# A change to a kernel

A Trainium2 kernel in raw Bass. Each change is traced through the code before it is run; then its result is given, and at the end why.

## The inputs

From the reference program:

~~~python
D_MODEL = 1024
BATCH = 1
SEQ = 256
DEPTH = 1
DEC_BATCH = 8
DEC_SEQ = 1
PAST_LEN = 2048
PAGE_SIZE = 128
N_HEADS = 16
QK_NOPE = 64
QK_ROPE = 32
QK_DIM = QK_NOPE + QK_ROPE
V_HEAD = 64
Q_LORA = 384
KV_LORA = 256
ROPE_THETA = 10000.0
CONV_CH = 1024
CONV_WIDTH = 31
CONV_BUF = CONV_WIDTH - 1
D_FF = 2816
N_BRANCH = 2
N_MOD = 9
Q_BLOCK = 128
EPS = 1e-6
IN_COLS = Q_LORA + KV_LORA + QK_ROPE + 2 * CONV_CH + N_BRANCH * D_MODEL
kernel_name = 'hybrid_mla_conformer_conv_macaron_step'
~~~

The reference program's inputs, by name, type and shape:

~~~text
x_prompt: float32 [1, 256, 1024]
x_sample: float32 [8, 1, 1024]
c_prompt: float32 [1, 1024]
c_sample: float32 [8, 1024]
cache_kv_latent: float32 [160, 128, 256]
cache_k_rope: float32 [160, 128, 32]
state_conv: float32 [8, 30, 1024]
page_table: int32 [8, 16]
w_ada: float32 [1024, 9216]
b_ada: float32 [9216]
g_norm_ffn1: float32 [1024]
w_ffn1_in: float32 [1024, 5632]
w_ffn1_out: float32 [2816, 1024]
g_norm_mix: float32 [1024]
w_in: float32 [1024, 4768]
g_q_lat: float32 [384]
w_uq: float32 [384, 16, 96]
g_q_head: float32 [96]
g_kv_lat: float32 [256]
w_uk: float32 [256, 16, 64]
w_uv: float32 [256, 16, 64]
g_k_head: float32 [96]
w_attn_out: float32 [16, 64, 1024]
w_dw: float32 [31, 1024]
b_dw: float32 [1024]
g_conv_norm: float32 [1024]
b_conv_norm: float32 [1024]
w_conv_out: float32 [1024, 1024]
w_out: float32 [1024, 1024]
g_norm_ffn2: float32 [1024]
w_ffn2_in: float32 [1024, 5632]
w_ffn2_out: float32 [2816, 1024]
~~~

## The kernel

This version passes the check below. Parts that the changes do not touch are left out, as marked.

~~~python
from contextlib import ExitStack
import numpy as np
import concourse.bass as bass
from concourse import mybir
F32 = mybir.dt.float32
F32R = mybir.dt.float32r
I32 = mybir.dt.int32
ALU = mybir.AluOpType
ACT = mybir.ActivationFunctionType
AX_X = mybir.AxisListType.X
ds = bass.ds
P = 128
D = 1024
KT = D // P
SEQ = 256
NB = 8
T = SEQ + NB
# ... lines 18 to 20 left out
NOPE, ROPE, VH = 64, 32, 64
QK = NOPE + ROPE
QL, KL = 384, 256
LAT = QL + KL + ROPE
LT = (QL + KL) // P
FF = 2816
FT = FF // P
CW = 31
# ... lines 29 to 32 left out
NMOD = 9
NS = 1 + NB
# ... lines 35 to 37 left out
SLOT = 1024
# ... lines 39 to 41 left out
GLU_BANKS = ((4, 6), (4, 6), (0, 2), (2, 6))
LAT_BANK = 0
UQ_BANKS = ((2, 3, 4), (5, 6, 7), (0, 1, 2))
V_BANKS = (6, 0)
# ... lines 46 to 55 stand in the diff
SF1, CF1, GF1, SM, CM, GM, SF2, CF2, GF2 = range(NMOD)
V_ADA, V_G1, V_GM, V_G2, V_BDW, V_GCN, V_BCN, V_GQH, V_GKH, V_N = 0, 72, 80, 88, 96, 104, 112, 120, 121, 122
# ... lines 58 to 66 stand in the diff
TAPS_FIRST = (2, 3, 3, 0, 2, 3, 0, 3, 3, 0, 3, 3, 0, 2, 2, 2)
GATE_PAGES = (3, 6, 9, 12)
GATE_BANKS = (2, 6, 4, 6, 4, 6, 4, 6)
OUT_KTS = [(0, 4), (4, 8), (8, 12), (12, 16), (16, 19), (19, 22)]
def constants():
    c = np.zeros((P, C_N), np.float32)
# ... lines 73 to 76 left out
    half = ROPE // 2
    inv = np.float32(10000.0) ** (-np.arange(half, dtype=np.float32) / np.float32(half))
# ... lines 79 to 90 left out
        self.eng, self.sem, self.n, self.i, self.step = eng, sem, 0, None, 0
    def done(self, ins):
        ins.then_inc(self.sem, 1)
        self.n += 1
    def value(self):
        return self.n if self.i is None else self.i * self.step + self.n
    def wait(self):
        self.eng.wait_ge(self.sem, self.value())
# ... lines 99 to 103 left out
def decoder_layer(nc, x, out):
    ctx = ExitStack()
    with ctx:
        def sem(name):
            return ctx.enter_context(nc.semaphore(name))
        base = [1152]
# ... lines 110 to 119 left out
        wH = sb("wH", [P, 4, SLOT], F32R)
        wL = sb("wL", [P, 4, SLOT], F32R)
        uH = sb("uH", [P, KT, T], F32R)
        uL = sb("uL", [P, KT, T], F32R)
        h = sb("h", [P, KT, T])
        u = sb("u", [P, KT, T])
        const = sb("const", [P, C_N])
        ones = sb("ones", [P, P])
        epsc = sb("epsc", [P, 1])
        vecT = sb("vecT", [P, V_N])
        gbc = sb("gbc", [P, B_N])
        mod = sb("mod", [P, NMOD * KT, NS])
        amod = sb("amod", [P, 3, KT, NS])
        wdw = sb("wdw", [P, KT, CW])
        rs = sb("rs", [P, T])
        rinv = sb("rinv", [P, T])
# ... lines 136 to 140 left out
        ident = const[:, C_ID:C_ID + P]
# ... lines 142 to 156 left out
        Z = W + 25088
        zbuf = sb("zbuf", [P, KT, CW - 1 + T], at=Z)
# ... lines 159 to 164 left out
        vrow = sb("vrow", [P, P], at=o); o += 512
        dwrow = sb("dwrow", [CW, D], at=o); o += 4096
        xrow = sb("xrow", [P, 2, D], at=o); o += 8192
        xsrow = sb("xsrow", [NB, D], at=o); o += 4096
        grow = sb("grow", [1, B_N], at=o); o += 3328
# ... lines 170 to 208 left out
        S = sb("S", [P, 2, NPG + 1, H], at=o + 4096)
# ... lines 210 to 244 left out
        warm = sb("warm", [P, 1], at=o)
        junk = u[:, :, :].rearrange("p a b -> p (a b)")
        KEYS = [[(0, 336, 0, 0), (336, 656, 1, H), (656, 1040, 2, H)],
                [(16, 400, 0, 0), (400, 720, 1, 0), (720, 1056, 2, 0)]]
        SQUARES = [[(0, 2, H, 320, 0), (2, 3, H, 384, 640)], [(0, 1, 0, 384, 0), (1, 3, 0, 320, 384)]]
# ... lines 250 to 255 stand in the diff
        vec_ps, gain_ps, x_ps, st_ps = map(sem, ["vec_ps", "gain_ps", "x_ps", "st_ps"])
        vec_sb, gain_sb, x_sb, st_sb = map(sem, ["vec_sb", "gain_sb", "x_sb", "st_sb"])
        wukh_done, wukl_done = sem("wukh_done"), sem("wukl_done")
        mod_turned = sem("mod_turned")
        qah_done = sem("qah_done")
        ada_in = [sem(f"ada_in{k}") for k in range(14)]
        ada_zero, ada_used, mod_done = sem("ada_zero"), sem("ada_used"), sem("mod_done")
# ... lines 263 to 266 left out
        w_hi, w_lo, w_used = sem("w_hi"), sem("w_lo"), sem("w_used")
        g_free = sem("g_free")
        sq_sum = sem("sq_sum")
        sq_done, ssq_ps, root_done, un_done, uh_done, u_ready = map(
            sem, ["sq_done", "ssq_ps", "root_done", "un_done", "uh_done", "u_ready"])
# ... lines 272 to 314 left out
        def wview(w):
            return w.rearrange("(k p) n -> p k n", p=P)
        @block.sync
        def _(sp):
# ... lines 319 to 327 stand in the diff
            def put(dst, src):
                sp.dma_start(dst, src).then_inc(written, 16)
                n_written[0] += 16
            sp.dma_start(const[:, C_ID:C_ID + P], x["const"][:, C_ID:C_ID + P]).then_inc(in_c, 16)
            sp.dma_start(crow[0:1, :], x["c_prompt"]).then_inc(in_c, 16)
            sp.dma_start(crow[1:NS, :], x["c_sample"]).then_inc(in_c, 16)
            sp.dma_start(xrow[:, :, :], x["x_prompt"].rearrange("o (t p) n -> p (o t) n", p=P)).then_inc(in_x, 16)
            sp.dma_start(xsrow[:, :], x["x_sample"].rearrange("b o n -> (b o) n")).then_inc(in_x, 16)
            def late_loads():
                sp.dma_start(table[:, :], x["page_table"].rearrange("b n -> (b n)").rearrange("(a n) -> a n", a=1)
                             ).then_inc(in_gain, 16)
                put(out["conv_state_sample"][:, 0:CW - 2, :], x["state_conv"][:, 1:CW - 1, :])
# ... lines 340 to 361 left out
            def ada_load(i, parts=range(4)):
                j, slot = ADA_ORDER[i], ADA_SLOT[i]
                if i in ADA_SLOT_FREE:
                    sp.wait_ge(ada_used, ADA_SLOT_FREE[i])
                for c in parts:
# ... lines 367 to 386 stand in the diff
                    late_loads()
                    lo_ = 7
                with sp.Fori(lo_, FT // 2) as j:
                    quad(j)
            def ffn_out(q0, w, between=()):
                v = wview(w)
                for n in range(24):
                    k0, k1 = OUT_KTS[n % 6]
                    col = 256 * (n // 6)
                    chunk(q0 + n // 4, n % 4, v[:, k0:k1, col:col + 256], k1 - k0, 256)
                    for i, c, after in between:
                        if after == n:
                            ada_load(i, (c,))
            def pair_stage(q0, v, col0, pairs):
                with sp.Fori(0, pairs // 2) as i:
                    for n in range(4):
                        col = col0 + 512 * i + 256 * (n // 2)
# ... lines 404 to 411 left out
            sp.wait_ge(w_used, 4 * Q_QKV)
            sp.dma_start(wukF[:, :, :], x["w_uk"].rearrange("(k p) h d -> p k (h d)", p=P)).then_inc(in_wuk, 16)
            def glu_quad(j):
                for k in range(4):
                    col = LAT + (1 - k // 2) * D + 256 * j
# ... lines 417 to 419 left out
            def query_chunk(n):
                k = (n + 2) % 4
                q = Q_UQV + (n + 2) // 4
                sp.wait_ge(w_lo, 4 * q + k - 3)
# ... lines 424 to 450 left out
            def gate_quad(i):
                for n in range(4):
                    col = gate_col + 512 * i + 256 * (n // 2)
                    chunk(Q_GATE + i, n, win[:, 4 * (n % 2):4 * (n % 2) + 4, ds(col, 256)], 4, 256)
            sp.wait_ge(w_lo, 4 * Q_GATE)
            ada_load(ADA_FFN)
            sp.wait_ge(w_used, 4 * Q_GATE)
# ... lines 458 to 464 left out
            sp.dma_start(out["conv_state_prompt"][0, :, :], zst[0:CW - 1, :]).then_inc(zst_out, 16)
            sp.dma_start(out["conv_state_sample"][:, CW - 2, :], zst[CW - 1:CW - 1 + NB, :]).then_inc(zst_out, 16)
            sp.wait_ge(in_gain, 80)
            first_pages(0, range(4))
            sp.wait_ge(ada_used, ADA_ATTN)
# ... lines 470 to 479 left out
            def square_stage(q, v, by_half, after):
                for n in range(8):
                    i, m, e = n // 4, n // 2 % 2, n % 2
                    half, m = (m, e) if by_half else (e, m)
                    col = 512 * i + 256 * m
# ... lines 485 to 490 left out
            sp.wait_ge(w_used, 4 * Q_CO)
# ... lines 492 to 494 left out
            for half in range(2):
                c = slice(512 * half, 512 * half + 512)
                for t, (t0, n) in ((0, TILES[0]), (2, TILES[2])) if half else enumerate(TILES):
                    sp.wait_ge(fin_sb, NT * half + min(t, NT - 1 - half) + 1)
# ... lines 499 to 503 left out
            sp.wait_ge(written, n_written[0])
            sp.wait_ge(zst_out, 32)
        @block.gpsimd
        def _(pool):
# ... lines 508 to 520 stand in the diff
            nc.gpsimd.memset(ktokS[:, :, NOPE:QK], 0.0)
            nc.gpsimd.memset(lqTn[:, :, :], 0.0)
            nc.gpsimd.memset(qbd[:, :, :, :], 0.0).then_inc(memz, 1)
            pool.wait_ge(pv_ps, H)
            nc.gpsimd.memset(S[:, :, NPG, :], NEG).then_inc(memz, 1)
            own = Own(pool, own_pool)
            g = nc.gpsimd
            def sample_rows(f_):
                ys, w = u[:, f_, SEQ:T], wdw[:, f_, :]
                own.done(g.tensor_tensor(ztmp[:, :, :], stbuf[:, f_, :, :],
                                         w[:, 0:CW - 1].unsqueeze(1).to_broadcast([P, NB, CW - 1]), ALU.mult))
                own.done(g.tensor_scalar(ys, zbuf[:, f_, CW - 1 + SEQ:CW - 1 + T], w[:, CW - 1:CW],
# ... lines 533 to 539 left out
            def conv_sum(f_):
# ... lines 541 to 543 left out
                else:
                    pool.wait_ge(ysum_done, f_)
                    g.tensor_tensor(ysum[:, :], ysum[:, :], u[:, f_, :], ALU.add).then_inc(ysum_done, 1)
            pool.wait_ge(st_sb, 4)
            sample_rows(0)
            for b in range(NB):
# ... lines 550 to 553 left out
                nc.gpsimd.tensor_tensor(krq[:, :, :], kr, kr, ALU.mult).then_inc(kr_sq, 1)
# ... lines 555 to 563 left out
            for kt in range(1, KT):
                pool.wait_ge(ysq_done, kt + 1)
                g.tensor_tensor(mrg[:, 0, :], mrg[:, 0, :], mrg[:, kt, :], ALU.add).then_inc(ysq_sum, 1)
# ... lines 567 to 569 left out
        def _(act):
            own = Own(act, own_act)
            f = nc.scalar.activation
            def ahead(q, k, width=SLOT):
                act.wait_ge(w_used, 4 * q + k + 1)
                hi(q + 1, k, width)
            def hi(q, k, width):
                act.wait_ge(w_in[k], 16 * q + 16)
                f(wH[:, k, 0:width], raw[:, k, 0:width], ACT.Copy).then_inc(w_hi, 1)
            act.wait_ge(memz, 1)
            for name, at in (("g_q_lat", B_GQL), ("g_kv_lat", B_GKL), ("g_q_head", B_GQH), ("g_k_head", B_GKH)):
                z = x[name].rearrange("(r n) -> r n", r=1)
                act.dma_start(grow[0:1, at:at + z.shape[1]], z).then_inc(in_gain, 16)
            for name, r in (("b_ada", V_ADA), ("g_norm_ffn1", V_G1), ("g_norm_mix", V_GM), ("g_norm_ffn2", V_G2),
                            ("b_dw", V_BDW), ("g_conv_norm", V_GCN), ("b_conv_norm", V_BCN)):
                z = x[name].rearrange("(r n) -> r n", n=P)
# ... lines 586 to 622 stand in the diff
            def gated_group(q, f0):
                def go(j, b):
                    for k in range(4):
                        ahead(q + j, k)
                    for m in range(2):
                        act.wait_ge(prod_done, f0 + 2 * j + m + 1)
                        f(sg[:, m, :], PS[:, b + 2 + m, 0:T], ACT.Silu).then_inc(sg_done, 1)
                    for m in range(2):
                        act.wait_ge(prod_done, f0 + 2 * j + m + 3)
                        f(aH[:, ds(2 * j + m, 1), :].rearrange("p o n -> p (o n)"), a32[:, m, :], ACT.Copy
                          ).then_inc(ah_done, 1)
                return go
            def ffn_in(q0, g0, f0):
                go = gated_group(q0, f0)
# ... lines 637 to 656 left out
            act.wait_ge(w_used, 4 * Q_QKV + 8)
# ... lines 658 to 670 left out
            f(ss6[:, :], ss6[:, :], ACT.Sqrt, bias=epsc[:, :]).then_inc(lat_root, 1)
# ... lines 672 to 676 left out
            def latent_hi():
                filled(act, "lat")
                f(latH[:, 3:5, 0:SEQ], PS[:, LAT_BANK, :].rearrange("p (a n) -> p a n", a=2), ACT.Copy).then_inc(latH_done, 1)
                f(latH[:, 0:2, 0:SEQ], PS[:, LAT_BANK + 1, :].rearrange("p (a n) -> p a n", a=2), ACT.Copy).then_inc(latH_done, 1)
# ... lines 681 to 683 left out
            def key_rows(t):
# ... lines 685 to 690 left out
                f(ktok[t][0:n, :, 0:NOPE], PS[0:n, 2 * t:2 * t + 2, :].rearrange("p a (h d) -> p (a h) d", d=NOPE),
                  ACT.Copy).then_inc(use_act, 1)
            def query_rows(p):
                act.wait_ge(w_used, 4 * Q_UQV + 2 * p + 4)
# ... lines 695 to 702 left out
            def head_root(i, n):
                z = hss[0:n, i, 0:H // 4 if i == NT else H]
                act.wait_ge(tok_root, 2 * i + 1)
                f(z, z, ACT.Sqrt, bias=epsc[0:n, :], scale=1.0 / QK).then_inc(tok_root, 1)
# ... lines 707 to 716 left out
            def by_head(name, dst, t, b, scale=1.0):
                filled(act, name)
                f(dst[:, :, 128 * t:128 * t + 128], PS[0:QK, b:b + 4, :].rearrange("p a (h n) -> p (a h) n", n=128),
                  ACT.Copy, scale=scale).then_inc(use_act, 1)
# ... lines 721 to 727 left out
            f(wukH, wukF[:, :, :], ACT.Copy).then_inc(wukh_done, 1)
# ... lines 729 to 745 left out
            act.wait_ge(w_used, 4 * Q_UQV + 2)
# ... lines 747 to 764 left out
            f(wukT[:, :, :].rearrange("p a b -> p (a b)"), PS[:, 4:8, :].rearrange("p a b -> p (a b)"),
              ACT.Copy).then_inc(use_act, 1)
# ... lines 767 to 818 left out
            def page_hi(pg, n):
# ... lines 820 to 823 left out
                f(kTH[:, n % 2, :], PS[:, 0, 0:KL], ACT.Copy).then_inc(kTH_done, 1)
            def page_sq(pg, n, s, b):
# ... lines 826 to 829 left out
                bank, c = SCORES[s]
# ... lines 831 to 836 left out
            def norm_roots(b, s):
                act.wait_ge(norm_sum, b + 1)
                f(nsum[:, s, :, :], nsum[:, s, :, :], ACT.Sqrt, bias=epsc[:, :], scale=1.0 / QK).then_inc(norm_root, 1)
# ... lines 840 to 866 left out
            def gate_columns(i):
                for k in range(2):
                    ahead(Q_GATE + i // 2, 2 * (i % 2) + k)
                f(sig[:, 2 * i:2 * i + 2, :], PS[:, GATE_BANKS[i]:GATE_BANKS[i] + 2, 0:T], ACT.Sigmoid).then_inc(g_free, 1)
# ... lines 871 to 884 left out
            f(oT[:, :, SEQ:T], PS[:, 1, 0:64].rearrange("p (f b) -> p f b", b=NB), ACT.Copy).then_inc(os_sb, 1)
# ... lines 886 to 888 left out
            for kt in range(KT):
                f(oH[:, kt, :], oT[:, kt, :], ACT.Copy).then_inc(oh_done, 1)
# ... lines 891 to 897 left out
            f(rs[:, :], PS[:, 3, 0:T], ACT.Sqrt, bias=epsc[:, :], scale=1.0 / D).then_inc(ysd_done, 1)
            gate_columns(6)
            gate_columns(7)
            def conv_gated(kt):
                act.wait_ge(yn_done, kt + 1)
                f(u[:, kt, :], u[:, kt, :], ACT.Silu, scale=vecT[:, V_GCN + kt:V_GCN + kt + 1],
                  bias=vecT[:, V_BCN + kt:V_BCN + kt + 1]).then_inc(ysilu_done, 1)
            conv_gated(0)
            for kt in range(KT):
# ... lines 907 to 909 left out
                f(yH[:, kt, :], u[:, kt, :], ACT.Copy).then_inc(yh_done, 1)
                ahead(Q_AO + kt // 4, kt % 4)
            f(warm[:, :], epsc[:, :], ACT.Sqrt)
            with act.Fori(0, 2) as j:
                for m in range(2):
# ... lines 915 to 917 left out
                    f(uH[:, ds(4 * j + 2 * m, 2), :], mrg[:, ds(4 * j + 2 * m, 2), :], ACT.Copy).then_inc(mh_done, 1)
# ... lines 919 to 942 left out
        def _(dve):
            own = Own(dve, own_dve)
            v = nc.vector
            def ahead(q, k, width=SLOT):
                lo(q + 1, k, width)
            def lo(q, k, width):
                dve.wait_ge(w_hi, 4 * q + k + 1)
                v.tensor_tensor(wL[:, k, 0:width], raw[:, k, 0:width], wH[:, k, 0:width].bitcast(F32),
                                ALU.subtract).then_inc(w_lo, 1)
            dve.sem_inc(kTL_done, 2)
# ... lines 953 to 966 stand in the diff
                own.done(v.tensor_scalar(m, m, 0.5, None, ALU.mult))
# ... lines 968 to 993 stand in the diff
            def mod_columns(i):
                dve.wait_ge(ada_used, i + 1)
                v.transpose(modt[:, :], PS[:, ADA_BANK[i], 0:P]).then_inc(mod_turned, 1)
                dve.wait_ge(mod_turned, i + 1)
                t = slice(4 * ADA_ORDER[i], 4 * ADA_ORDER[i] + 4)
                own.done(v.tensor_tensor(mod[:, t, :], modt[:, :].rearrange("p (a b) -> p a b", a=4)[:, :, 0:NS],
                                         vecT[:, t].unsqueeze(2).to_broadcast([P, 4, NS]), ALU.add))
                own.wait()
                dve.sem_inc(mod_done, 1)
# ... lines 1003 to 1024 stand in the diff
                        ahead(q0 + j, k)
                    dve.wait_ge(g_free, g0 + j + 2)
                    for m in range(2):
                        dve.wait_ge(sg_done, f0 + 2 * j + m + 1)
                        dve.wait_ge(ah_done, h0 + 2 * j + m + 1)
                        v.tensor_tensor(a32[:, m, :], sg[:, m, :], PS[:, b + m, 0:T], ALU.mult
                                        ).then_inc(prod_done, 1)
                    for m in range(2):
                        dve.wait_ge(ah_done, h0 + 2 * j + m + 3)
                        t = ds(2 * j + m, 1)
                        i_ = v.tensor_tensor(aL[:, t, :].rearrange("p o n -> p (o n)"), a32[:, m, :],
                                             aH[:, t, :].rearrange("p o n -> p (o n)").bitcast(F32), ALU.subtract)
                    i_.then_inc(g_free, 1)
# ... lines 1038 to 1043 left out
            def residual(m, b, gate, g):
# ... lines 1045 to 1050 left out
                dve.wait_ge(g_free, g + 2)
# ... lines 1052 to 1054 left out
                v.tensor_tensor(hs, hs, tmp8[:, :, :], ALU.add).then_inc(g_free, 1)
            def ffn_out(q0, g0, gate, last):
                for n in range(24):
                    if n % 6 == 5:
                        dve.wait_ge(w_used, 4 * q0 + n + 1)
# ... lines 1060 to 1092 left out
            def rotate(dst, src, t, n, heads):
                half = ROPE // 2
# ... lines 1095 to 1123 left out
            dve.wait_ge(memz, 5)
            own.done(v.tensor_copy(kvn[0:NB, :], lat[0:NB, 2, QL:QL + KL]))
            def gated(j):
                dve.wait_ge(w_used, 4 * Q_GLU[j] + 4)
# ... lines 1128 to 1133 left out
                dve.sem_inc(g_free, 1)
            def head_sum(i, n):
# ... lines 1136 to 1147 left out
                v.tensor_reduce(hss[0:n, i, :], junk[0:n, 0:H * QK].rearrange("p (h d) -> p h d", h=H),
                                AX_X, ALU.add).then_inc(tok_root, 1)
# ... lines 1150 to 1171 left out
            def query_rope(t):
                part = qtokS[:, :, NOPE:QK] if t == 2 else qtok[:, t, :, NOPE:QK]
# ... lines 1174 to 1359 left out
            def subtract(b, s):
# ... lines 1361 to 1424 left out
            dve.wait_ge(memz, 6)
# ... lines 1426 to 1450 left out
            v.tensor_tensor(olat[:, :, :, :], PS[:, 0, 0:256].rearrange("p (k b h) -> p k h b", k=2, b=NB),
                            den[:, :, :].rearrange("p b h -> p h b").unsqueeze(1).to_broadcast([P, 2, H, NB]),
                            ALU.mult).then_inc(os_sb, 1)
# ... lines 1454 to 1456 left out
            for kt in range(KT):
                v.scalar_tensor_tensor(out=u[:, kt, :], in0=PS[:, 2, 0:T], scalar=-1.0 / D, in1=u[:, kt, :],
                                       op0=ALU.mult, op1=ALU.add).then_inc(yc_done, 1)
# ... lines 1460 to 1470 left out
            for kt in range(KT):
                v.tensor_tensor(u[:, kt, :], u[:, kt, :], rinv[:, :], ALU.mult).then_inc(yn_done, 1)
# ... lines 1473 to 1478 left out
            dve.wait_ge(g_free, G_AO + 2)
            for j in range(2):
                for m in range(2):
# ... lines 1482 to 1485 left out
                    dve.wait_ge(w_used, 4 * (Q_AO + j) + 2 * m + 2)
                    b = 4 * ((G_AO + m) % 2)
                    v.tensor_tensor(mrg[:, t, :], sig[:, t, :], PS[:, b:b + 2, 0:T], ALU.mult).then_inc(g_free, 1)
            with dve.Fori(0, 2) as j:
                own.loop(j, 2)
                for m in range(2):
                    for k in range(2):
                        ahead(Q_CO + j, 2 * m + k)
                    dve.wait_ge(w_used, 4 * (Q_CO + j) + 2 * m + 2)
# ... lines 1495 to 1499 left out
                    v.tensor_tensor(mrg[:, t, :], mrg[:, t, :], ctmp[:, :, :], ALU.add).then_inc(mrg_done, 1)
                    dve.wait_ge(mh_done, 2 * j + m + 1)
                    v.tensor_tensor(uL[:, t, :], mrg[:, t, :], uH[:, t, :].bitcast(F32), ALU.subtract
                                    ).then_inc(g_free, 1)
                own.end(2)
            with dve.Fori(0, 2) as j:
                own.loop(j, 2)
                for m in range(2):
# ... lines 1508 to 1510 left out
                    dve.wait_ge(w_used, 4 * (Q_WO + j) + m + 3)
# ... lines 1512 to 1525 left out
        def _(pe):
            mm = nc.tensor.matmul
            tr = nc.tensor.transpose
            def product(dst, a, b, start, stop):
                mm(dst, a[0], b[0], start=start, stop=False)
                mm(dst, a[0], b[1], start=False, stop=False)
                return mm(dst, a[1], b[0], start=False, stop=stop)
            def pair(q, ks, kts, banks, mov, nk, norm=None, tail=None, rows=None):
                for i, (dq, k) in enumerate(ks):
                    pe.wait_ge(w_lo, 4 * (q + dq) + k + 1)
                    if tail is not None and i == len(ks) - 1:
                        pe.wait_ge(g_free, tail)
                    k0, k1 = kts[i]
# ... lines 1539 to 1545 stand in the diff
                    i_.then_inc(w_used, 1)
                    if rows is not None and i == 2:
                        pe.wait_ge(g_free, rows[1])
                        out_rows(0, 4).then_inc(fin_ps, 1)
                        out_rows(4, 6)
            pe.wait_ge(in_c, 48)
            for kt in range(KT):
                i_ = tr(PS[:, 3, NS * kt:NS * kt + NS], crow[:, P * kt:P * kt + P], ident[0:NS, 0:NS])
            i_.then_inc(c_ps, 1)
            pe.wait_ge(in_x, 32)
            for kt in range(KT):
                if kt >= 4:
                    pe.wait_ge(x_sb, kt - 3)
                c = slice(P * kt, P * kt + P)
                bank = (0, 1, 4, 5)[kt % 4]
                for t in range(2):
                    tr(PS[:, bank, 128 * t:128 * t + 128], xrow[:, t, c], ident)
# ... lines 1563 to 1569 stand in the diff
                i_.then_inc(ssq_ps, 1)
            def mod_rows(i):
                slot, use = ADA_SLOT[i], ADA_SLOT[:i].count(ADA_SLOT[i]) + 1
                bank = ADA_BANK[i]
                if bank in ADA_BANK[:i]:
                    pe.wait_ge(mod_turned, max(k for k in range(i) if ADA_BANK[k] == bank) + 1)
                for kt in range(KT):
                    if kt % 4 == 0:
                        pe.wait_ge(ada_in[2 * slot + kt // 4], 32 * use)
                    w = adaw[slot][:, kt, :].rearrange("p (t g c) -> p g t c", t=4, c=QUAD)
                    for g in range(4):
                        i_ = mm(PS[QUAD * g:QUAD * g + NS, bank, 0:P], csil[:, kt, :], w[:, g, :, :],
# ... lines 1582 to 1606 stand in the diff
                def go(j, b, norm=None):
                    pe.wait_ge(g_free, g0 + j + 1)
                    pair(q0 + j, ks[0], kts, b, (uH, uL), KT, norm)
# ... lines 1610 to 1616 stand in the diff
            def out_rows(k0, k1):
                for t, (t0, n) in enumerate(TILES):
                    for kt in range(k0, k1):
                        i_ = tr(PS[0:n, FIN_BANKS[t][kt // 4], 128 * (kt % 4):128 * (kt % 4) + 128],
                                h[:, kt, t0:t0 + n], ident)
                return i_
            def ffn_out(q0, g0, norm=None):
                for i in range(2):
                    for n in range(2):
                        pe.wait_ge(g_free, g0 + 2 * i + n + 1)
                        if norm is not None:
# ... lines 1628 to 1640 left out
            def pairs(q0, g0, mov, lo_, hi_):
                with pe.Fori(lo_, hi_) as j:
                    for m in range(2):
                        pe.wait_ge(g_free, g0 + 2 * j + m + 1)
                        pair(q0 + j, [(0, 2 * m), (0, 2 * m + 1)], [(0, 4), (4, 8)], 4 * ((g0 + m) % 2), mov, KT)
            ffn_in(Q_FFN1_IN, G_FFN1_IN, 0)
            ffn_out(Q_FFN1_OUT, G_FFN1_OUT, 1)
            def strips(dst, a, parts, start, stop):
                for g in range(4):
                    i_ = mm(dst[QUAD * g:QUAD * g + a.shape[1], :], a, parts[g], start=start, stop=stop)
                return i_
            def latent_samples(kt):
                k = kt % 4
                pe.wait_ge(w_in[k], 16 * (Q_QKV + kt // 4) + 16)
# ... lines 1655 to 1661 stand in the diff
                q, k = Q_QKV + kt // 4, kt % 4
                if kt == 4:
# ... lines 1664 to 1670 stand in the diff
                    i_ = product(PS[0:n, 2 * t + 1, 0:LAT - QL], a, (wH[:, k, QL:LAT], wL[:, k, QL:LAT]),
                                 kt == 0, kt == KT - 1)
                i_.then_inc(w_used, 1)
            def glu(j, part):
                za, zb = GLU_BANKS[j]
                pair(Q_GLU[j], [(0, 2 * part), (0, 2 * part + 1)], [(0, 4), (4, 8)], zb if part == 0 else za, (uH, uL), KT)
            def lat_t(dst, t, c0, w):
                n = TILES[t][1]
                return tr(dst, lat[0:n, t, c0:c0 + w], ident[0:n, 0:n])
            pe.wait_ge(mod_turned, ADA_FFN)
# ... lines 1681 to 1698 left out
            pe.wait_ge(g_free, G_GLU + 3)
            glu(1, 1)
            pe.wait_ge(wukl_done, 1)
            for t, (t0, n) in enumerate(TILES):
                if t == 0:
                    read(pe, "lat")
                if t == 2:
                    pe.wait_ge(g_free, G_GLU + 4)
# ... lines 1707 to 1716 left out
            for n_ in range(2):
                pe.wait_ge(w_lo, 4 * Q_UQV + n_ + 1)
# ... lines 1719 to 1726 left out
                i_.then_inc(w_used, 1)
            for n_ in range(6):
# ... lines 1729 to 1739 left out
                pe.wait_ge(w_lo, 4 * q + k + 1)
                for t, (t0, n) in enumerate(TILES[0:2]):
                    bank, c0 = UQ_BANKS[n_ // 2][t], 256 * (n_ % 2)
# ... lines 1743 to 1746 left out
                i_.then_inc(w_used, 1)
# ... lines 1748 to 1777 left out
            pe.wait_ge(g_free, G_GLU + 5)
# ... lines 1779 to 1786 left out
            pe.wait_ge(g_free, G_GLU + 6)
# ... lines 1788 to 1803 left out
            def scores(hd):
# ... lines 1805 to 1808 left out
                mm(PS[:, b, 128:384], qT[:, hd, 128:256], kT[:, hd, :], start=True, stop=True).then_inc(sc_ps, 1)
            def turn_state(i):
                if i == 0:
                    pe.wait_ge(in_st, 32)
                    pe.wait_ge(mod_turned, ADA_ATTN)
# ... lines 1814 to 1828 left out
            def values(hd):
# ... lines 1830 to 1838 left out
                mm(PS[:, b, c], pTs[:, hd % 2, 256:384], vtok[:, 1, vc], start=False, stop=True).then_inc(pv_ps, 1)
            def denominator(b, s):
                pe.wait_ge(lsum_done, b + 1)
                mm(PS[:, 0, 448:448 + H], ones[:, :], lsum[:, s, :], start=True, stop=True).then_inc(den_ps, 1)
            def turn(use, s, n, pg, b, first):
# ... lines 1844 to 1854 left out
                tr(PS[:, 0, 128:256], kv2[:, NPG * s + n, 128:256], ident).then_inc(kT_ps, 1)
# ... lines 1856 to 1937 left out
            pe.wait_ge(g_free, G_GATE + 3)
# ... lines 1939 to 1961 left out
            mm(PS[:, 2, 0:T], ones[:, :], ysum[:, :], start=True, stop=True).then_inc(mean_ps, 1)
            for i in range(3, 6):
                pe.wait_ge(g_free, G_GATE + i + 1)
                gate_pair(i)
            pe.wait_ge(ysq_sum, KT - 1)
            mm(PS[:, 3, 0:T], ones[:, :], mrg[:, 0, :], start=True, stop=True).then_inc(var_ps, 1)
            for i in range(6, 8):
                pe.wait_ge(g_free, G_GATE + i + 1)
                gate_pair(i)
            pe.wait_ge(ol2_done, KT)
# ... lines 1972 to 1986 stand in the diff
                        if j == 0 and half == 0:
                            pe.wait_ge(g_free, G_CO + 4)
                            pe.wait_ge(mrg_done, 3 + m)
                        elif half == 0:
                            pe.wait_ge(g_free, G_WO + 3 + m)
                        elif j == 0:
                            pe.wait_ge(g_free, G_WO + 2)
                        halves(Q_WO + j, half, m, 4 * ((G_WO + m) % 2))
            mod_rows(ADA_ATTN)
            early_squares(2, 2)
            mod_rows(ADA_ATTN + 1)
            ffn_in(Q_FFN2_IN, G_FFN2_IN, 2)
            ffn_out(Q_FFN2_OUT, G_FFN2_OUT)
            pe.wait_ge(g_free, G_END + 2)
# ... lines 2001 to 2021 left out
~~~

## The check

Each version is built for the chip and then run in the instruction-level simulator with its race detector on. The run must end, and the outputs must be finite and agree with the reference within bounds. A version can fail by a data race, a semaphore race, a deadlock, NaN or inf, wrong values, a read of memory that it has not written, or a refusal by the build. The simulator fills memory that was never written with NaN and refuses most reads of bytes that still belong to an earlier tile.

## Change 1, to the kernel above

~~~diff
--- before.py
+++ after.py
@@ -46,10 +46,10 @@
 G_FFN1_IN, G_FFN1_OUT, G_GLU, G_GATE, G_AO, G_CO, G_WO, G_FFN2_IN, G_FFN2_OUT, G_END = (
     0, 11, 15, 19, 27, 31, 35, 39, 50, 54)
 ADA_J, ADA_W = 18, 512
-ADA_ORDER = [2, 3, 0, 1, 4, 5, 8, 9, 6, 7, 10, 11, 12, 13, 14, 15, 16, 17]
-ADA_SLOT = [0, 1, 2, 3, 4, 5, 3, 4, 5, 3, 4, 5, 3, 0, 1, 2, 5, 6]
+ADA_ORDER = [2, 0, 3, 1, 4, 5, 8, 9, 6, 7, 10, 11, 12, 13, 14, 15, 16, 17]
+ADA_SLOT = [3, 4, 5, 6, 3, 4, 5, 3, 4, 5, 3, 4, 5, 0, 1, 2, 5, 6]
 ADA_FRONT, ADA_FFN, ADA_ATTN = 4, 13, 16
-ADA_BANK = [6, 2] * 5 + [6, 7, 6, 7, 6, 7, 3, 7]
+ADA_BANK = [6, 2, 6, 7] + [6, 2] * 3 + [6, 7, 6, 7, 6, 7, 3, 7]
 ADA_BETWEEN = ((6, 7), (8,), (9,))
 ADA_SLOT_FREE = {i: max(k for k in range(i) if ADA_SLOT[k] == ADA_SLOT[i]) + 1
                  for i in range(ADA_J) if ADA_SLOT[i] in ADA_SLOT[:i]}
@@ -58,9 +58,10 @@
 B_GQL, B_GKL, B_GQH, B_GKH, B_N = 0, 384, 640, 736, 832
 C_ID, C_MASK, C_ROPE, C_NEW, C_SEL, C_N = 0, 128, 512, 704, 832, 848
 QUAD = 32
+NORMED = (0, KT + 2, 2 * KT + 3)
 STRIPS = [slice(QUAD * g, QUAD * g + NB) for g in range(4)]
 LATQ = LAT // 4
-SUMMED = (4, 5, 3)
+SUMMED = (7, 5, 3)
 FIN_BANKS = ((2, 3), (6, 7), (0, 1))
 VALUES_PAGE = 10
 TAPS = (0, 1, 1, 0, 2, 2, 1, 2, 2, 2, 7, 3, 2, 3, 1, 2)
@@ -250,6 +251,7 @@
         SCORES = [(0, 0), (2, 320)]
         PS = ctx.enter_context(nc.psum_tensor("PS", [P, 8, 512], F32))
         in_c, c_ps, csil_done = sem("in_c"), sem("c_ps"), sem("csil_done")
+        in_row = sem("in_row")
         in_vec, in_gain, in_wuk, in_x, in_st, in_wuv = map(
             sem, ["in_vec", "in_gain", "in_wuk", "in_x", "in_st", "in_wuv"])
         memz = sem("memz")
@@ -319,9 +321,7 @@
             def chunk(q, k, src, n_k, width, first=False, strips=0):
                 if strips:
                     sp.wait_ge(s_used, strips)
-                if first:
-                    sp.wait_ge(ada_used, 1)
-                else:
+                if not first:
                     sp.wait_ge(w_lo, 4 * q + k - 3)
                 sp.dma_start(raw[:, k, 0:n_k * width].rearrange("p (k n) -> p k n", k=n_k), src
                              ).then_inc(w_in[k], 16)
@@ -367,20 +367,22 @@
                     sp.dma_start(adaw[slot][:, 2 * c:2 * c + 2, :],
                                  ada_v[:, 2 * c:2 * c + 2, ADA_W * j:ADA_W * j + ADA_W]
                                  ).then_inc(ada_in[2 * slot + c // 2], 16)
-            for i in range(ADA_FRONT):
-                ada_load(i)
             def ffn_in(q0, w, first=False):
                 v = wview(w)
-                def quad(j, first=False, between=()):
+                def quad(j, between=()):
                     for k in range(4):
                         col = (k // 2) * FF + 256 * j
-                        chunk(q0 + j, k, v[:, 4 * (k % 2):4 * (k % 2) + 4, ds(col, 256)], 4, 256, first)
+                        chunk(q0 + j, k, v[:, 4 * (k % 2):4 * (k % 2) + 4, ds(col, 256)], 4, 256)
                         for i, c, after in between:
                             if after == k:
                                 ada_load(i, (c,))
                 lo_ = 0
                 if first:
-                    quad(0, True)
+                    for half in range(2):
+                        ada_load(2 * half)
+                        ada_load(2 * half + 1)
+                        for m in range(2):
+                            chunk(q0, 2 * half + m, v[:, 4 * half:4 * half + 4, ds(m * FF, 256)], 4, 256, first=True)
                     for j in range(1, 7):
                         i, c = ADA_FRONT + (j - 1) // 2, 2 * ((j - 1) % 2)
                         quad(j, between=((i, c, 1), (i, c + 1, 3)))
@@ -508,13 +510,14 @@
             nc.gpsimd.memset(vrow[:, :], 0.0).then_inc(memz, 1)
             nc.gpsimd.memset(ones[:, :], 1.0).then_inc(memz, 1)
             nc.gpsimd.memset(epsc[:, :], EPS).then_inc(memz, 1)
-            nc.gpsimd.memset(zbuf[:, :, 0:CW - 1], 0.0).then_inc(memz, 1)
             def early_sum(n):
                 for kt in range(1, SUMMED[n] + 1):
                     pool.wait_ge(sq_done, KT * n + kt + 1)
                     nc.gpsimd.tensor_tensor(u[:, 0, :], u[:, 0, :], u[:, kt, :], ALU.add).then_inc(sq_sum, 1)
                     pool.wait_ge(sq_sum, sum(SUMMED[:n]) + kt)
             early_sum(0)
+            pool.wait_ge(ada_used, ADA_FRONT)
+            nc.gpsimd.memset(zbuf[:, :, 0:CW - 1], 0.0).then_inc(memz, 1)
             early_sum(1)
             pool.wait_ge(ada_used, ADA_FFN)
             nc.gpsimd.memset(kvn[:, :], 0.0)
@@ -586,37 +589,42 @@
                 act.dma_start(vrow[r:r + z.shape[0], :], z).then_inc(in_vec, 16)
             for name, r in (("g_q_head", V_GQH), ("g_k_head", V_GKH)):
                 act.dma_start(vrow[r:r + 1, 0:QK], x[name].rearrange("(r n) -> r n", r=1)).then_inc(in_vec, 16)
-            act.dma_start(dwrow[:, :], x["w_dw"]).then_inc(in_vec, 16)
-            act.dma_start(const[:, P:C_N], x["const"][:, P:C_N]).then_inc(in_vec, 16)
+            act.dma_start(dwrow[:, :], x["w_dw"]).then_inc(in_row, 16)
+            act.dma_start(const[:, P:C_N], x["const"][:, P:C_N]).then_inc(in_row, 16)
             act.wait_ge(c_ps, 1)
             f(csil[:, :, :], PS[:, 3, 0:KT * NS].rearrange("p (a b) -> p a b", b=NS), ACT.Silu).then_inc(csil_done, 1)
             act.wait_ge(memz, 3)
+            f(warm[:, :], epsc[:, :], ACT.Sqrt)
             def squares(n, kts=range(KT)):
                 for kt in kts:
                     f(u[:, kt, :], h[:, kt, :], ACT.Square).then_inc(sq_done, 1)
             def root(n, bank):
                 act.wait_ge(ssq_ps, n + 1)
                 f(rs[:, :], PS[:, bank, 0:T], ACT.Sqrt, bias=epsc[:, :], scale=1.0 / D).then_inc(root_done, 1)
-            def shifted(n):
-                act.wait_ge(un_done, 9 * n + 1)
-                f(uH[:, :, SEQ:T], u[:, :, SEQ:T], ACT.Copy).then_inc(uh_done, 1)
+            def shifted(n, half=None):
+                kts = range(KT) if half is None else range(4 * half, 4 * half + 4)
+                base = NORMED[n] + (half or 0) * 5
+                act.wait_ge(un_done, base + 1)
+                f(uH[:, kts.start:kts.stop, SEQ:T], u[:, kts.start:kts.stop, SEQ:T], ACT.Copy).then_inc(uh_done, 1)
                 shift = (SF1, SM, SF2)[n]
-                for kt in range(KT):
-                    act.wait_ge(un_done, 9 * n + kt + 2)
+                for i, kt in enumerate(kts):
+                    act.wait_ge(un_done, base + i + 2)
                     f(uH[:, kt, 0:SEQ], u[:, kt, 0:SEQ], ACT.Identity,
                       bias=mod[:, KT * shift + kt, 0:1]).then_inc(uh_done, 1)
             for kt in range(KT):
                 act.wait_ge(x_sb, kt + 1)
                 squares(0, (kt,))
+            root(0, 3)
             act.wait_ge(vec_ps, 1)
-            f(vecT[:, :], PS[:, 7, 72:72 + V_N], ACT.Copy)
-            f(wdw[:, :, :].rearrange("p a b -> p (a b)"), PS[:, 7, 200:200 + KT * CW], ACT.Copy).then_inc(vec_sb, 1)
-            root(0, 0)
-            act.wait_ge(ada_used, 2)
+            f(vecT[:, :], PS[:, 7, P:P + V_N], ACT.Copy).then_inc(vec_sb, 1)
             hi(0, 0, SLOT)
-            shifted(0)
-            for k in range(1, 4):
-                hi(0, k, SLOT)
+            hi(0, 1, SLOT)
+            shifted(0, 0)
+            hi(0, 2, SLOT)
+            shifted(0, 1)
+            hi(0, 3, SLOT)
+            act.wait_ge(vec_ps, 2)
+            f(wdw[:, :, :].rearrange("p a b -> p (a b)"), PS[:, 7, 256:256 + KT * CW], ACT.Copy).then_inc(vec_sb, 1)
             def group_squares(n, g0, g):
                 act.wait_ge(g_free, g0 + g + 3)
                 squares(n, (2 * g, 2 * g + 1))
@@ -953,14 +961,15 @@
             dve.sem_inc(knsum_done, 2)
             dve.sem_inc(g_free, 2)
             dve.sem_inc(prod_done, 2)
-            for m in range(2):
-                v.memset(PS[:, ADA_BANK[m], 0:P], 0.0).then_inc(ada_zero, 1)
-            def scales(n):
+            for bank in (6, 2, 7):
+                v.memset(PS[:, bank, 0:P], 0.0).then_inc(ada_zero, 1)
+            def scales(n, half=None):
                 part, g = ((CF1, V_G1), (CM, V_GM), (CF2, V_G2))[n]
+                a, e = (0, KT) if half is None else (4 * half, 4 * half + 4)
                 own.wait()
                 own.done(v.scalar_tensor_tensor(
-                    out=amod[:, n, :, :], in0=mod[:, KT * part:KT * part + KT, :], scalar=1.0,
-                    in1=vecT[:, g:g + KT].unsqueeze(2).to_broadcast([P, KT, NS]), op0=ALU.add, op1=ALU.mult))
+                    out=amod[:, n, a:e, :], in0=mod[:, KT * part + a:KT * part + e, :], scalar=1.0,
+                    in1=vecT[:, g + a:g + e].unsqueeze(2).to_broadcast([P, e - a, NS]), op0=ALU.add, op1=ALU.mult))
             def half_gate(part):
                 own.wait()
                 m = mod[:, KT * part:KT * part + KT, :]
@@ -968,26 +977,29 @@
             def invert(n):
                 dve.wait_ge(root_done, n + 1)
                 own.done(v.reciprocal(rinv[:, :], rs[:, :]))
-            def prenorm(n):
+            def prenorm(n, half=None):
                 shift = KT * (SF1, SM, SF2)[n]
-                own.wait()
-                us = u[:, :, SEQ:T]
-                own.done(v.tensor_tensor(us, h[:, :, SEQ:T], rinv[:, SEQ:T].unsqueeze(1).to_broadcast([P, KT, NB]),
-                                         ALU.mult))
-                own.wait()
-                own.done(v.tensor_tensor(us, us, amod[:, n, :, 1:NS], ALU.mult))
-                own.wait()
-                v.tensor_tensor(us, us, mod[:, shift:shift + KT, 1:NS], ALU.add).then_inc(un_done, 1)
+                a, e = (0, KT) if half is None else (4 * half, 4 * half + 4)
+                base = NORMED[n] + (half or 0) * 5
+                own.wait()
+                us = u[:, a:e, SEQ:T]
+                own.done(v.tensor_tensor(us, h[:, a:e, SEQ:T],
+                                         rinv[:, SEQ:T].unsqueeze(1).to_broadcast([P, e - a, NB]), ALU.mult))
+                own.wait()
+                own.done(v.tensor_tensor(us, us, amod[:, n, a:e, 1:NS], ALU.mult))
+                own.wait()
+                v.tensor_tensor(us, us, mod[:, shift + a:shift + e, 1:NS], ALU.add).then_inc(un_done, 1)
                 def scaled(kt):
                     v.scalar_tensor_tensor(out=u[:, kt, 0:SEQ], in0=h[:, kt, 0:SEQ], scalar=amod[:, n, kt, 0:1],
                                            in1=rinv[:, 0:SEQ], op0=ALU.mult, op1=ALU.mult).then_inc(un_done, 1)
-                scaled(0)
-                dve.wait_ge(uh_done, 9 * n + 1)
-                v.tensor_tensor(uL[:, :, SEQ:T], us, uH[:, :, SEQ:T].bitcast(F32), ALU.subtract).then_inc(u_ready, 1)
-                for kt in range(KT):
-                    if kt + 1 < KT:
+                scaled(a)
+                dve.wait_ge(uh_done, base + 1)
+                v.tensor_tensor(uL[:, a:e, SEQ:T], us, uH[:, a:e, SEQ:T].bitcast(F32), ALU.subtract
+                                ).then_inc(u_ready, 1)
+                for kt in range(a, e):
+                    if kt + 1 < e:
                         scaled(kt + 1)
-                    dve.wait_ge(uh_done, 9 * n + kt + 2)
+                    dve.wait_ge(uh_done, base + kt - a + 2)
                     v.scalar_tensor_tensor(out=uL[:, kt, 0:SEQ], in0=u[:, kt, 0:SEQ],
                                            scalar=mod[:, shift + kt, 0:1], in1=uH[:, kt, 0:SEQ].bitcast(F32),
                                            op0=ALU.add, op1=ALU.subtract).then_inc(u_ready, 1)
@@ -1003,22 +1015,19 @@
             for kt in range(KT):
                 dve.wait_ge(x_ps, kt + 1)
                 v.tensor_copy(h[:, kt, :], PS[:, (0, 1, 4, 5)[kt % 4], 0:T]).then_inc(x_sb, 1)
+            invert(0)
+            dve.wait_ge(vec_sb, 1)
+            for half in range(2):
+                mod_columns(2 * half)
+                scales(0, half)
+                lo(0, 2 * half, SLOT)
+                mod_columns(2 * half + 1)
+                prenorm(0, half)
+                lo(0, 2 * half + 1, SLOT)
             dve.wait_ge(gain_ps, 1)
             for n, w in ((0, 512), (1, B_N - 512)):
                 i_ = v.tensor_copy(gbc[:, 512 * n:512 * n + w], PS[:, 4 + n, 0:w])
             i_.then_inc(gain_sb, 1)
-            invert(0)
-            dve.wait_ge(vec_sb, 1)
-            mod_columns(0)
-            mod_columns(1)
-            scales(0)
-            mod_columns(2)
-            dve.wait_ge(ada_used, 3)
-            lo(0, 0, SLOT)
-            mod_columns(3)
-            prenorm(0)
-            for k in range(1, 4):
-                lo(0, k, SLOT)
             def ffn_in(q0, g0, f0, h0):
                 def go(j, b):
                     for k in range(4):
@@ -1539,7 +1548,7 @@
                     for m in range(2):
                         for kt in range(k0, k1):
                             if norm is not None and m == 0:
-                                pe.wait_ge(u_ready, (KT + 1) * norm + kt + 2)
+                                pe.wait_ge(u_ready, NORMED[norm] + kt + 2)
                             c = slice((kt - k0) * 256 + 128 * m, (kt - k0) * 256 + 128 * m + 128)
                             i_ = product(PS[:, banks + m, 0:mov[0].shape[2]], (wH[:, k, c], wL[:, k, c]),
                                          (mov[0][:, kt, :], mov[1][:, kt, :]), kt == 0, kt == nk - 1)
@@ -1563,7 +1572,7 @@
                 tr(PS[:, bank, SEQ:T], xsrow[:, c], ident[0:NB, 0:NB]).then_inc(x_ps, 1)
             def early_squares(n, bank):
                 pe.wait_ge(sq_sum, sum(SUMMED[:n + 1]))
-                mm(PS[:, bank, 0:T], ones[:, :], u[:, 0, :], start=True, stop=False)
+                i_ = mm(PS[:, bank, 0:T], ones[:, :], u[:, 0, :], start=True, stop=SUMMED[n] == KT - 1)
                 for kt in range(SUMMED[n] + 1, KT):
                     pe.wait_ge(sq_done, KT * n + kt + 1)
                     i_ = mm(PS[:, bank, 0:T], ones[:, :], u[:, kt, :], start=False, stop=(kt == KT - 1))
@@ -1582,25 +1591,26 @@
                                 start=(kt == 0), stop=(kt == KT - 1))
                 i_.then_inc(ada_used, 1)
             pe.wait_ge(csil_done, 1)
-            pe.wait_ge(ada_zero, 2)
+            pe.wait_ge(ada_zero, 3)
+            pe.wait_ge(x_sb, KT)
+            early_squares(0, 3)
             mod_rows(0)
-            pe.wait_ge(x_sb, KT)
-            early_squares(0, 0)
-            pe.wait_ge(in_gain, 64)
-            mm(PS[:, 4, :], ones[0:1, :], grow[0:1, 0:512], start=True, stop=True)
-            mm(PS[:, 5, 0:B_N - 512], ones[0:1, :], grow[0:1, 512:B_N], start=True, stop=True).then_inc(gain_ps, 1)
-            pe.wait_ge(in_vec, 16 * 11)
-            tr(PS[:, 7, 72:72 + V_N], vrow[0:V_N, :], ident[0:V_N, 0:V_N])
-            for kt in range(KT):
-                i_ = tr(PS[:, 7, 200 + CW * kt:200 + CW * kt + CW], dwrow[:, P * kt:P * kt + P], ident[0:CW, 0:CW])
-            i_.then_inc(vec_ps, 1)
+            pe.wait_ge(in_vec, 16 * 9)
+            tr(PS[:, 7, P:P + V_N], vrow[0:V_N, :], ident[0:V_N, 0:V_N]).then_inc(vec_ps, 1)
             mod_rows(1)
-            mod_rows(2)
-            mod_rows(3)
-            pe.wait_ge(vec_sb, 1)
             pe.wait_ge(root_done, 1)
-            pe.wait_ge(gain_sb, 1)
-            pe.wait_ge(mod_turned, ADA_FRONT)
+            pe.wait_ge(mod_turned, 2)
+            def halves(q, half, m, b, base=None):
+                k = 2 * half + m
+                pe.wait_ge(w_lo, 4 * q + k + 1)
+                for n in range(2):
+                    for kt in range(4 * half, 4 * half + 4):
+                        if base is not None and n == 0:
+                            pe.wait_ge(u_ready, base + kt + 2)
+                        c = slice((kt - 4 * half) * 256 + 128 * n, (kt - 4 * half) * 256 + 128 * n + 128)
+                        i_ = product(PS[:, b + n, 0:T], (wH[:, k, c], wL[:, k, c]), (uH[:, kt, :], uL[:, kt, :]),
+                                     kt == 0, kt == KT - 1)
+                i_.then_inc(w_used, 1)
             def ffn_in(q0, g0, norm):
                 ks = [(0, k) for k in range(2)], [(0, k) for k in range(2, 4)]
                 kts = [(0, 4), (4, 8)]
@@ -1610,7 +1620,29 @@
                     if norm == 2:
                         pe.wait_ge(mod_turned, ADA_J)
                     pair(q0 + j, ks[1], kts, b + 2, (uH, uL), KT)
-                go(0, 4 * (g0 % 2), norm)
+                if norm == 0:
+                    pe.wait_ge(g_free, g0 + 1)
+                    for half in range(2):
+                        for m in range(2):
+                            halves(q0, half, m, 2 * m, half)
+                            if half == m == 0:
+                                mod_rows(2)
+                                pe.wait_ge(vec_sb, 1)
+                                mod_rows(3)
+                        if half == 0:
+                            pe.wait_ge(in_row, 32)
+                            for kt in range(KT):
+                                i_ = tr(PS[:, 7, 256 + CW * kt:256 + CW * kt + CW], dwrow[:, P * kt:P * kt + P],
+                                        ident[0:CW, 0:CW])
+                            i_.then_inc(vec_ps, 1)
+                            pe.wait_ge(in_gain, 64)
+                            mm(PS[:, 4, :], ones[0:1, :], grow[0:1, 0:512], start=True, stop=True)
+                            mm(PS[:, 5, 0:B_N - 512], ones[0:1, :], grow[0:1, 512:B_N], start=True, stop=True).then_inc(gain_ps, 1)
+                    pe.wait_ge(gain_sb, 1)
+                    pe.wait_ge(vec_sb, 2)
+                    pe.wait_ge(mod_turned, ADA_FRONT)
+                else:
+                    go(0, 4 * (g0 % 2), norm)
                 with pe.Fori(0, 5) as i:
                     for n in range(2):
                         go(2 * i + 1 + n, 4 * ((g0 + 1 + n) % 2))
@@ -1655,7 +1687,7 @@
                 strips(PS[:, 4, 0:LATQ], u[:, kt, SEQ:T],
                        [raw[:, k, LATQ * g:LATQ * g + LATQ] for g in range(4)], kt == 0, kt == KT - 1
                        ).then_inc(s_used, 1)
-            pe.wait_ge(un_done, KT + 2)
+            pe.wait_ge(un_done, NORMED[1] + 1)
             for kt in range(4):
                 latent_samples(kt)
             for kt in range(KT):
@@ -1664,7 +1696,7 @@
                     for n in range(4, KT):
                         latent_samples(n)
                 pe.wait_ge(w_lo, 4 * q + k + 1)
-                pe.wait_ge(u_ready, KT + 1 + kt + 2)
+                pe.wait_ge(u_ready, NORMED[1] + kt + 2)
                 for t, (t0, n) in enumerate(TILES[0:2]):
                     a = (uH[:, kt, t0:t0 + n], uL[:, kt, t0:t0 + n])
                     product(PS[0:n, 2 * t, 0:QL], a, (wH[:, k, 0:QL], wL[:, k, 0:QL]), kt == 0, kt == KT - 1)
@@ -1972,15 +2004,6 @@
             pairs(Q_AO, G_AO, (oH, oL), 0, 2)
             pe.wait_ge(yl_done, KT)
             pairs(Q_CO, G_CO, (yH, yL), 0, 2)
-            def halves(q, half, m, b):
-                k = 2 * half + m
-                pe.wait_ge(w_lo, 4 * q + k + 1)
-                for n in range(2):
-                    for kt in range(4 * half, 4 * half + 4):
-                        c = slice((kt - 4 * half) * 256 + 128 * n, (kt - 4 * half) * 256 + 128 * n + 128)
-                        i_ = product(PS[:, b + n, 0:T], (wH[:, k, c], wL[:, k, c]), (uH[:, kt, :], uL[:, kt, :]),
-                                     kt == 0, kt == KT - 1)
-                i_.then_inc(w_used, 1)
             for j in range(2):
                 for half in range(2):
                     for m in range(2):
~~~

### Trace

1. Hunks in order.
 - Tables: `ADA_ORDER`, `ADA_SLOT` and `ADA_BANK` change, so the first four blocks use slots 3 to 6 and banks 6, 2, 6, 7. `NORMED` = (0, 10, 19) is new, and `SUMMED[0]` goes from 4 to 7.
 - A new semaphore `in_row` is added.
 - SP: the first chunks no longer wait, and they load by K half, each behind two ada blocks.
 - Pool: the `zbuf` memset moves behind `ada_used` 4.
 - ACT: `dwrow` and the rest of `const` count on `in_row`. There is an early write to `warm`, `shifted` works by halves, `vecT` is read from bank 7 at 128, and `wdw` from bank 7 at 256.
 - DVE: three banks are zeroed, `scales` and `prenorm` work by halves, and the gain copy moves later.
 - PE: squares go to bank 3. `halves` moves up and serves the first quad, with `mod_rows(2)`, `mod_rows(3)`, the `dwrow` transposes and the gain products inside it.
 - PE waits on `un_done` and `u_ready` now use `NORMED`.

2. Slots. Can the first chunk drop `sp.wait_ge(ada_used, 1)`? The old waits were `ada_used` 1 before `raw`, 2 before `wH` and 3 before `wL`, which fits slots 0, 1 and 2 lying over those buffers. A slot holds 8*512*4 = 16384 bytes, the same as `[P, 4, SLOT]`. The new front uses slots 3 to 6, so the removed waits have nothing left to guard. Block 4 reuses slot 3 behind `ada_used` 1. Block 13 is now the first use of slot 0: `use` = 1 and the wait is 32, matching two 16-increments per half. What else slots 4 to 6 overlie is in lines left out, and so is the address of `warm`.

3. Counts. Does `NORMED` agree with the increments? In norm 0 each half gives one sample increment and four `kt` increments, 5 per half and 10 in all. `prenorm` for half 1 has base 5, and `shifted` uses the same base. PE waits `u_ready >= base + kt + 2` with `base` = `half`: 2 to 5 for half 0, and 7 to 10 for half 1 (increment 6 is the samples). Norm 1 starts at 10, so its `kt` = 0 waits for 12, which is right. The latent samples wait `un_done` 11, also right.

4. Squares. `early_sum(0)` runs `kt` 1 to 7 and raises `sq_sum` to 7. `early_squares(0, 3)` waits for 7 and issues one product with `stop` true. The loop `range(8, 8)` is empty, and `i_` is set by the first product. Bank 3 previously held the `crow` transposes; PE has passed `csil_done` by then, so ACT has read them.

5. Weight layout. Chunk `2*half + m` holds rows `4*half` to `4*half+3` at column `m*FF`. `halves` uses the same `k`, writing banks 0,1 for `m` = 0 and 2,3 for `m` = 1. `start` falls on `kt` 0 and `stop` on `kt` 7. Between the halves PE writes only banks 4 to 7, so no `first_mm` clears the open groups. ACT's Silu reads `b + 2 + m`, the FF columns, as before.

6. Banks 0 to 3 before the first product: `x_sb` 8 covers 0 and 1, `mod_turned` 2 covers 2, and `root_done` 1 covers 3. All three waits stand ahead of `halves`.

7. Modulation order. `ADA_ORDER` 2, 0 gives scale tiles 0 to 3 and then shift tiles 0 to 3; 3, 1 give the other half. `scales(0, half)` follows `mod_columns(2*half)` and `prenorm` follows the next one, with `own.wait()` between.

8. Split loads. `in_vec` receives 7 + 2 = 9 DMAs, so 144 is right. The remaining `const` columns are ordered for DVE: PE waits `in_row` 32 before it raises `gain_ps`, and DVE waits for `gain_ps`. `in_gain` reaches 64 before `late_loads`, since quad 2 cannot be loaded until PE has passed that wait.

9. Deadlock. ACT runs `hi(0,0)`, `hi(0,1)`, `shifted(0,0)`, `hi(0,2)`, `shifted(0,1)`, `hi(0,3)`. DVE runs block 0, `lo(0,0)`, block 1, norm half 0, `lo(0,1)`, block 2, `lo(0,2)`, block 3, norm half 1, `lo(0,3)`. PE supplies `ada_used` 1 and 2 before the products, and 3 and 4 after the first `halves`, which needs only `w_lo` 1 and `u_ready` 5. No cycle appears.

10. Bank 7, taken in full. PE writes vector transposes to columns 128 to 249. ACT copies them and raises `vec_sb` to 1. PE passes `pe.wait_ge(vec_sb, 1)` before `mod_rows(3)` writes columns 0 to 127, so that pair is ordered. DVE then reads bank 7 in `mod_columns(3)`: `v.transpose(modt[:, :], PS[:, ADA_BANK[i], 0:P]).then_inc(mod_turned, 1)`.

11. Meanwhile PE runs `halves(q0, 0, 1, 2, 0)` and passes `pe.wait_ge(in_row, 32)`. It then issues `tr(PS[:, 7, 256 + CW * kt:...` into the same bank. Is that after DVE's read? `halves` for `half` 0, `m` 1 waits `w_lo` 2 and `u_ready` up to 5. DVE meets both before even `mod_columns(2)`. `in_row` comes from DMAs alone. `pe.wait_ge(mod_turned, ADA_FRONT)` comes only after half 1. Nothing therefore orders the transposes against the read of bank 7.

12. Can they meet in time? DVE reaches `mod_columns(3)` only after `lo(0, 2)`, which waits for chunk 2, queued behind ada blocks 2 and 3, and for ACT's `hi(0, 2)`. PE after block 3 has one group of 24 products and then the transposes, so the two come close together. The columns differ (0 to 127 against 256 to 503), but the partitions and bank are the same. The Trainium skill's PSUM page says two engines on one bank and quadrant collide even at disjoint columns, and that guarding must go by bank, not address.

13. ACT's later `wdw` read of bank 7 is ordered: `hi(0, 3)` follows `shifted(0, 1)`, whose `un_done` comes after `mod_columns(3)`. The products of go 1 in banks 4 to 7 sit behind `gain_sb`, `vec_sb` 2 and `mod_turned` 4. Only the pair in step 11 is open.

14. Weighing. Counts, slots and layout hold. The one fault on the printed lines is the unordered PE write to bank 7 against DVE's transpose of block 3. The bytes are disjoint, so values would not change in a byte-exact model, and a detector that goes by bytes would let it by. One that honours banks would report a conflict. The forecast is a data race in the form of a PSUM bank conflict.

Verdict before the run: it fails with a data race (chance of passing: 36 in 100).

### Result

The version failed with a data race.

~~~text
PsumBankConflict: PSUM bank conflict (core 0): PE WRITE(PS) and the earlier DVE READ(PS) both use PSUM bank 7, partitions 0-31, and nothing orders them: the earlier instruction is DVE instruction #36 and engine PE is only synchronized with DVE instructions through #31.
Prior Instruction I-4343 : DVE StreamTranspose wait:S[ada_used]>=4 out=[dt.float32@modt_72_set:[[128, 128], [1, 128]]] in=[dt.float32@PS_set+3584:[[4096, 128], [1, 128]]]  update:S[mod_turned]++1
Current Instruction I-7748 :  PE Matmult wait:S[in_row]>=32 out=[dt.float32@PS_set+3840:[[4096, 128], [1, 31]]] in=[dt.float32@const_56_set:[[848, 31], [1, 31]], dt.float32@dwrow_93_set:[[1024, 31], [1, 128]]] start_tensor_calc=True stop_tensor_calc=True is_transpose=True tile_size=(32, 128) tile_position=(0, 0) 
Prior Instruction Traceback:
  File
~~~

## Trying a fix

Step 11 found this fault: DVE instruction #36, the block 3 transpose read of bank 7, is unordered against the PE transpose of `dwrow` at column 256, since PE knows DVE only through #31. The repair waits for `mod_turned` 4 before those transposes.

~~~diff
--- before.py
+++ after.py
@@ -1632,4 +1632,5 @@
                         if half == 0:
                             pe.wait_ge(in_row, 32)
+                            pe.wait_ge(mod_turned, ADA_FRONT)
                             for kt in range(KT):
                                 i_ = tr(PS[:, 7, 256 + CW * kt:256 + CW * kt + CW], dwrow[:, P * kt:P * kt + P],
~~~

The wait puts every `dwrow` transpose behind DVE's fourth `mod_turned` increment, so the bank 7 read is finished. No cycle arises: DVE needs `ada_used` 4 and `lo(0, 2)`, PE has already issued `mod_rows(3)`, and ACT's `hi(0, 2)` needs only its chunk and the first normed half. The remaining risk is a second fault further on, such as an overlay in lines left out, which the stop concealed. Chance of passing: 82 in 100.

The patched version passed the check.

The run confirms that the added wait removes the reported conflict and that no deadlock or further fault follows in the simulator; the patched version was not run on a chip. The patch cures the fault and keeps the change's layout. It gives up the overlap of the `dwrow` transposes and gain products with DVE's turn of block 3. Half 1's products had no such overlap to give up: `u_ready` 7 already follows that turn. The later wait for `mod_turned` 4 is now redundant.

## Why change 1 failed

The columns are disjoint, but the deciding rule, in the message and on the Trainium skill's PSUM page, is by bank and quadrant. In the passing kernel before the change, the `dwrow` transposes preceded blocks 1 to 3, and the front blocks used banks 6 and 2 only, so DVE had no turn of bank 7 to meet.

On a chip the PSUM page gives `PSUM_COLLISION` and wrong reads if the two overlap in time; whether they would here is not run.

The trace in hindsight. The forecast was right, by the right cause. Steps 10 and 11 decided it and hold, and step 12 applied the bank rule that holds.

The patched version's pass supports the counts, slots and layout of steps 2 to 9 in the simulator only. Step 2's doubt about what slots 4 to 6 and `warm` overlie rested on left-out lines; the pass raises no fault there. No second fault was named, and none showed.

To carry over. When a PSUM access is moved, list the reads and writes of other engines in the same bank and quadrant, whatever their columns, and for each find the wait that orders the two; a wait placed after the later access does not count.
